# A change to a kernel

A Trainium2 kernel in raw Bass. Each change is traced through the code before it is run; then its result is given, and at the end why.

## The inputs

From the reference program:

~~~python
D_MODEL = 1024
BATCH = 1
SEQ = 256
DEPTH = 2
MEM_LEN = 256
MIX_WIDTH = D_MODEL
HG_WIDTH = MIX_WIDTH // 2
HG_HEADS = 4
HG_DK = HG_WIDTH // HG_HEADS
HG_DV = HG_WIDTH // HG_HEADS
HG_CHUNK = 64
ATT_WIDTH = MIX_WIDTH - HG_WIDTH
ATT_HEADS = 8
ATT_DH = ATT_WIDTH // ATT_HEADS
DILATED_PATTERNS = ((128, 1), (512, 4), (2048, 16))
ROPE_THETA = 10000.0
X_HEADS = 4
X_DH = D_MODEL // X_HEADS
N_GROUPS = 4
EXPERTS_PER_GROUP = 4
N_EXPERTS = N_GROUPS * EXPERTS_PER_GROUP
TOP_K_IN_GROUP = 2
EXPERT_FF = 512
NORM_EPS = 1e-6
IN_PROJ_WIDTH = 4 * HG_WIDTH + 3 * ATT_WIDTH
IN_SPLITS = (HG_WIDTH, 2 * HG_WIDTH, 3 * HG_WIDTH, 4 * HG_WIDTH,
             4 * HG_WIDTH + ATT_WIDTH, 4 * HG_WIDTH + 2 * ATT_WIDTH)
kernel_name = 'hybrid_hgrn2_dilated_attn_hmoe'
F32 = jnp.float32
_drawn_inputs = setup_inputs
def setup_inputs(seed: int = 0) -> dict:
    key = jax.random.key(seed)
    ks = jax.random.split(key, 24)
    def w(k, shape, fan_in):
        return jax.random.normal(k, shape, F32) * (fan_in ** -0.5)
    def gain(k, shape):
        return 1.0 + 0.02 * jax.random.normal(k, shape, F32)
    return {
        'x': jax.random.normal(ks[0], (BATCH, SEQ, D_MODEL), F32),
        'mem': jax.random.normal(ks[1], (BATCH, MEM_LEN, D_MODEL), F32),
        'positions': (jnp.arange(SEQ, dtype=jnp.int32)[None, :]
                      + jax.random.randint(ks[2], (BATCH, 1), 0, 4096, dtype=jnp.int32)),
        'norm_mix': gain(ks[3], (DEPTH, D_MODEL)),
        'w_in': w(ks[4], (DEPTH, D_MODEL, IN_PROJ_WIDTH), D_MODEL),
        'hg_lower_bounds': 1.0 + 0.1 * jax.random.normal(ks[5], (DEPTH, HG_WIDTH), F32),
        'hg_out_norm': gain(ks[6], (DEPTH, HG_WIDTH)),
        'w_out': w(ks[7], (DEPTH, MIX_WIDTH, D_MODEL), MIX_WIDTH),
        'norm_cross': gain(ks[8], (DEPTH, D_MODEL)),
        'norm_mem': gain(ks[9], (DEPTH, D_MODEL)),
        'wq_x': w(ks[10], (DEPTH, D_MODEL, D_MODEL), D_MODEL),
        'wkv_x': w(ks[11], (DEPTH, D_MODEL, 2 * D_MODEL), D_MODEL),
        'wo_x': w(ks[12], (DEPTH, D_MODEL, D_MODEL), D_MODEL),
        'norm_ffn': gain(ks[13], (DEPTH, D_MODEL)),
        'w_router_group': w(ks[14], (DEPTH, D_MODEL, N_GROUPS), D_MODEL),
        'w_router_expert': w(ks[15], (DEPTH, D_MODEL, N_EXPERTS), D_MODEL),
        'w_gate': w(ks[16], (DEPTH, N_EXPERTS, D_MODEL, EXPERT_FF), D_MODEL),
        'w_up': w(ks[17], (DEPTH, N_EXPERTS, D_MODEL, EXPERT_FF), D_MODEL),
        'w_down': w(ks[18], (DEPTH, N_EXPERTS, EXPERT_FF, D_MODEL), EXPERT_FF),
        'norm_final': gain(ks[19], (D_MODEL,)),
    }
def setup_inputs(seed=0):
    import zlib
    import numpy as np
    out = dict(_drawn_inputs(seed))
    spreads = {}
    factors = {'norm_cross': 4.041, 'norm_mem': 3.051, 'norm_final': 2.844}
    for name, (base, spread) in spreads.items():
        noise = np.random.default_rng([zlib.crc32(name.encode()), seed]).standard_normal(out[name].shape)
        drawn = base * np.exp(spread * noise) if base else spread * noise
        out[name] = __import__('jax').numpy.asarray(drawn.astype(out[name].dtype))
    for name, factor in factors.items():
        out[name] = (out[name] * factor).astype(out[name].dtype)
    return out
~~~

## The kernel

This version passes the check below. Parts that the changes do not touch are left out, as marked.

~~~python
from contextlib import ExitStack
import numpy as np
import concourse.bass as bass
from concourse import mybir
P = 128
ALU = mybir.AluOpType
# ... lines 7 to 12 stand in the diff
T = 256
M = T // P
DEPTH = 2
HG_HEADS = 4
ATT_HEADS = 8
DH = 64
X_HEADS = 4
X_DH = D // X_HEADS
N_GROUPS = 4
N_EXPERTS = 16
FF = 512
W = 512
# ... lines 25 to 27 left out
SLOTS = 6
UNITS = ["hf", "hq", "hi", "aq", "ak", "av", "hg", "k0", "k1", "v0", "v1", "o0", "o1", "q0", "q1", "p0", "p1", "router"]
MIX_ROUNDS = len(UNITS) // SLOTS
PAIRS = N_EXPERTS // 2
ROUNDS = MIX_ROUNDS + PAIRS
def job_list():
    quarters = [(m, c) for m in range(M) for c in range(2)]
    jobs = [(f"t1_{m}{c}", "D") for m, c in quarters]
# ... lines 36 to 44 left out
    jobs += [(f"ap{m}{g}", "D") for m, g in quarters]
    jobs += [(f"t2_{m}{c}", "A") for m, c in quarters]
    jobs += [(f"wo{n}{m}", "D") for n in range(2) for m in range(M)]
    jobs += [(f"t3_{m}{c}", "D") for m, c in quarters]
    jobs += [(f"qx{k}", "A") for k in range(4)]
    jobs += [(f"sx{m}{g}", "A") for m, g in quarters]
    jobs += [(f"pt{m}{c}", "D") for m, c in quarters]
    jobs += [(f"px{m}{g}", "D") for m, g in quarters]
# ... lines 53 to 59 stand in the diff
EMPTIER = dict(JOBS)
NTH = {n: sum(w == EMPTIER[n] for _, w in JOBS[:i + 1]) for i, (n, _) in enumerate(JOBS)}
EMPTIED = {w: sum(x == w for _, x in JOBS) for w in "AD"}
LAST_USE = {"hf": "hf1", "hq": "hq1", "hi": "hi1", "aq": "aq1", "ak": "ak1", "av": "av1", "hg": "hg1",
# ... lines 64 to 85 stand in the diff
            return ctx.enter_context(nc.sbuf_tensor(name, shape, dt))
        def sem(name):
            return ctx.enter_context(nc.semaphore(name))
        ring = sb("ring", [P, SLOTS, 4096])
        x = sb("x", [P, M, D])
        xs = sb("xs", [P, M, D])
        hT = sb("hT", [P, C, T])
        memT = sb("memT", [P, C, T])
# ... lines 94 to 97 left out
        work = sb("work", [P, 4, HG_HEADS * T])
        S = sb("S", [P, M, HG_HEADS, P])
        PT = sb("PT", [P, 3, ATT_HEADS, P])
        S01 = PT[:, 2, 0:HG_HEADS, :]
        KT = sb("KT", [P, 8, T])
        Vx = sb("Vx", [P, M, D])
        lev = sb("lev", [P, 8, P])
        bias0 = sb("bias0", [P, P])
        bias10 = sb("bias10", [P, P])
        cnt = sb("cnt", [P, 2, P])
        ident = sb("ident", [P, P])
        gains = sb("gains", [P, DEPTH, 40])
        cur = sb("cur", [P, 40])
        og = sb("og", [P, W])
# ... lines 112 to 120 stand in the diff
        TOT = work[:, 3, :].rearrange("p (a t) -> p a t", a=HG_HEADS)
        E = work[:, :, :].rearrange("p a b -> p (a b)")
        attT = xs[:, :, :].rearrange("p a (g t) -> p (a g) t", t=T)
        QxT = rot[:, :].rearrange("p (n t) -> p n t", t=T)
        Px = work[:, 0:2, :].rearrange("p m (h s) -> p m h s", s=T)
        PTx = PT[:, 0:2, :, :].rearrange("p a (b h) t -> p (a b) h t", h=HG_HEADS)
# ... lines 127 to 141 left out
        banks = [ctx.enter_context(nc.psum_tensor(f"bank{i}", [P, W], F32)) for i in range(8)]
# ... lines 143 to 146 left out
        zeroed = sem("zeroed")
# ... lines 148 to 155 left out
        empt = {"A": sem("emptied_by_scalar"), "D": sem("emptied_by_vector")}
# ... lines 157 to 168 left out
        hsq_done = sem("hsq_done")
        hms_done = sem("hms_done")
        hrs_done = sem("hrs_done")
        y_done = sem("y_done")
# ... lines 173 to 184 stand in the diff
            return banks[NAMES.index(name) % 8]
        def wait_job(eng, L, name):
            eng.wait_ge(job_done, L * NJ + NAMES.index(name) + 1)
        def wait_emptied(eng, L, name):
            who = EMPTIER[name]
            eng.wait_ge(empt[who], L * EMPTIED[who] + NTH[name])
# ... lines 191 to 208 left out
        actb = work[:, 0, :].rearrange("p (m n) -> p m n", m=M)
        actT = work[:, 1, 0:W].rearrange("p (c t) -> p c t", c=4)
        gexp = work[:, 2, :].rearrange("p (m n) -> p m n", m=M)
        HALF_PI = float(np.pi / 2)
        logits = wsm[:, 0:40].rearrange("p (m n) -> p m n", m=M)
        ngmx = wsm[:, 40:42]
        gsum = wsm[:, 42:44]
        lexp = wsm[:, 44:52].rearrange("p (m n) -> p m n", m=M)
        e2 = wsm[:, 52:54]
        pad8 = wsm[:, 56:72].rearrange("p (m n) -> p m n", m=M)
        top8 = wsm[:, 72:88].rearrange("p (m n) -> p m n", m=M)
        idx8 = wsm[:, 88:104].rearrange("p (m n) -> p m n", m=M)
        oneg = wsm[:, 104:112].rearrange("p (m n) -> p m n", m=M)
# ... lines 222 to 231 stand in the diff
            for L in range(DEPTH):
# ... lines 233 to 239 stand in the diff
                    sp.dma_start(unit(name, n), src).then_inc(loaded[s], 16)
                with sp.Fori(0, PAIRS) as p:
# ... lines 242 to 248 stand in the diff
        @block.tensor
        def _(pe):
            def wait_unit(L, name):
                u = UNITS.index(name)
                pe.wait_ge(loaded[u % SLOTS], 16 * ROUNDS * L + 16 * (u // SLOTS + 1))
            def open_bank(L, name):
                i = NAMES.index(name)
                if i >= 8:
                    wait_emptied(pe, L, NAMES[i - 8])
                return banks[i % 8]
            def close(ins):
                ins.then_inc(job_done, 1)
# ... lines 261 to 268 left out
            def project(L, name, lhs, m, w):
                b = open_bank(L, name)
                for c in range(C):
                    last = nc.tensor.matmul(b[:, :], lhs[:, c, m * P:(m + 1) * P], w[:, c, :], start=(c == 0), stop=(c == C - 1))
                close(last)
            def project_T(L, name, rhs, w, n2):
                b = open_bank(L, name)
                for k in range(2):
                    for c in range(C):
# ... lines 278 to 284 stand in the diff
            for m in range(M):
                for c2 in range(2):
                    b = banks[4 + 2 * m + c2]
                    for k, s in enumerate(by_columns(memrow, m, c2)):
                        last = nc.tensor.transpose(b[:, k * P:(k + 1) * P], s, ident[:, :])
                    last.then_inc(mem_tr, 1)
            pe.wait_ge(mem_kept, 4)
            for L in range(DEPTH):
# ... lines 293 to 436 left out
                b = open_bank(L, "rt")
                for c in range(C):
                    last = nc.tensor.matmul(b[0:NR, 0:T], unit("router", NR)[:, c, :], hT[:, c, :], start=(c == 0), stop=(c == C - 1))
                close(last)
                wait_emptied(pe, L, "rt")
                b = open_bank(L, "rl")
# ... lines 443 to 485 stand in the diff
            with nc.allow_non_contiguous_dma(reason="small vectors, once"):
                for l in range(DEPTH):
                    act.dma_start(gains[:, l, 0:32].rearrange("p (g c) -> p g c", g=4),
                                  gains_in[:, l, :].rearrange("g (p c) -> p g c", c=C)).then_inc(small_loaded, 16)
                    act.dma_start(gains[:, l, 32:36], lb_in[l, :].rearrange("(h p) -> p h", p=P)).then_inc(small_loaded, 16)
                act.dma_start(early[:, 0:M].bitcast(I32), pos_in.rearrange("(m p) -> p m", p=P)).then_inc(small_loaded, 16)
                act.dma_start(early[:, 64:96], inv_in.partition_broadcast(P)).then_inc(small_loaded, 16)
            act.wait_ge(mem_loaded, 16)
            act.wait_ge(zeroed, 1)
            for m in range(M):
                nc.scalar.activation(sq, E[:, m * D:(m + 1) * D], ACT.Square, accum_out=mss[:, m:m + 1]).then_inc(mem_sq, 1)
                act.wait_ge(mem_sq, m + 1)
            act.wait_ge(lb_max, 1)
            nc.scalar.activation(gains[:, :, 36:40], gains[:, :, 36:40], ACT.Exp).then_inc(lb_exp, 1)
# ... lines 500 to 502 left out
            def squares(count):
                for m in range(M):
                    nc.scalar.activation(sq, x[:, m, :], ACT.Square, accum_out=ss[:, m:m + 1]).then_inc(sq_done, 1)
# ... lines 506 to 512 stand in the diff
                squares(6 * L)
                def empty(name, dst, func=ACT.Copy, scale=1.0, view=None):
                    wait_job(act, L, name)
                    src = bank(name)[:, :] if view is None else view
                    nc.scalar.activation(dst, src, func, scale=scale).then_inc(empt["A"], 1)
                def halves(name):
# ... lines 519 to 524 stand in the diff
                    empty(f"hi{m}", hi[:, m, :])
                for m in range(M):
                    empty(f"av{m}", vaug[:, m, :, 0:DH], view=bank(f"av{m}")[:, :].rearrange("p (h d) -> p h d", d=DH))
                for m in range(M):
                    wait_job(act, L, f"hg{m}")
                    nc.scalar.activation(gg[:, m, :], bank(f"hg{m}")[:, :], ACT.Exp, scale=-1.0).then_inc(gate_exp, 1)
                for w, name in enumerate(("qT", "kT")):
# ... lines 532 to 548 left out
                for m in range(M):
                    wait_job(act, L, f"hp{m}")
                    nc.scalar.activation(rot[:, m * W:(m + 1) * W], bank(f"hp{m}")[:, :], ACT.Square).then_inc(hsq_done, 1)
# ... lines 552 to 563 left out
                for m in range(M):
                    for g in range(2):
# ... lines 566 to 570 left out
                        last.then_inc(empt["A"], 1)
# ... lines 572 to 574 left out
                empty("rt", early[0:20, 0:T], view=bank("rt")[0:20, 0:T])
                act.wait_ge(lmax_done, 2 * L + 1)
                for m in range(M):
                    last = nc.scalar.activation(lexp[:, m, :], logits[:, m, 0:N_GROUPS], ACT.Exp, bias=ngmx[:, m:m + 1],
                                                accum_out=gsum[:, m:m + 1])
# ... lines 580 to 598 stand in the diff
            squares(6 * DEPTH)
            for m in range(M):
                act.wait_ge(fin_done, m + 1)
                act.dma_start(out[m * P:(m + 1) * P, :], xs[:, m, :]).then_inc(out_done, 16)
            act.wait_ge(out_done, 16 * M)
        @block.gpsimd
        def _(pool):
            chain = Chain(pool, pool_chain)
            link = chain.link
            nc.gpsimd.memset(sm[:, :], 0.0).then_inc(zeroed, 1)
            pool.wait_ge(zeroed, 1)
            nc.gpsimd.iota(PT[:, 0, 0, :].bitcast(I32), pattern=[[1, P]], base=P, channel_multiplier=-1)
            nc.gpsimd.iota(PT[:, 1, 0, :].bitcast(I32), pattern=[[1, P]], base=0, channel_multiplier=0)
            nc.gpsimd.iota(PT[:, 1, 1, :].bitcast(I32), pattern=[[0, P]], base=0, channel_multiplier=1).then_inc(iota_done, 1)
# ... lines 613 to 615 left out
            nc.gpsimd.memset(ident[:, :], 0.0).then_inc(ident_done, 1)
            pool.wait_ge(ident_done, 1)
            nc.gpsimd.affine_select(out=ident[:, :], in_=ident[:, :], compare_op=ALU.not_equal, fill=1.0, base=0,
                                    pattern=[[-1, P]], channel_multiplier=1).then_inc(ident_done, 1)
            nc.gpsimd.memset(S[:, :, :, :], 0.0)
            nc.gpsimd.memset(pad8[:, :, :], NEG)
            nc.gpsimd.memset(vaug[:, :, :, :], 1.0).then_inc(zeroed, 1)
            def root(dst, src, n, width):
                link(nc.gpsimd.tensor_scalar(dst, src, 1.0 / n, EPS, ALU.mult, ALU.add))
# ... lines 625 to 635 stand in the diff
                    root(rstd, ss, D, 2).then_inc(rstd_done, 1)
                norm(0)
                tot_n = 0
                pool.wait_ge(f_done, 2 * L + 2)
# ... lines 640 to 649 left out
                for j in range(7):
                    h = 1 << j
                    tj = [F] + tots
                    for m in range(M):
# ... lines 654 to 656 left out
                        nc.gpsimd.tensor_tensor(kv, kv, tv.unsqueeze(3).to_broadcast([P, HG_HEADS, P // (2 * h), h]), ALU.mult)\
                          .then_inc(k_done, 1)
                        pool.wait_ge(k_done, 14 * L + 2 * j + m + 1)
                for m in range(M):
                    pool.wait_ge(hms_done, 2 * L + m + 1)
# ... lines 662 to 676 stand in the diff
            tmp = PT[:, 2, 0, :].bitcast(I32)
            ge, le, m4, m16 = (PT[:, 2, k, :] for k in range(1, 5))
            V.tensor_scalar(ge, dif, float(P), None, ALU.is_ge)
            V.tensor_scalar(le, dif, float(P), None, ALU.is_le)
            link(V.tensor_scalar(tmp, dif, 3, None, ALU.bitwise_and))
# ... lines 682 to 687 stand in the diff
            link(V.tensor_tensor(m4, m4, m16, ALU.add))
            link(V.tensor_tensor(cnt[:, 1, :], le, m4, ALU.add))
            link(V.tensor_scalar(m4, m4, 1.0, None, ALU.add))
            link(V.tensor_tensor(cnt[:, 0, :], ge, m4, ALU.mult))
            link(V.tensor_tensor(fi, fi, pi, ALU.bitwise_xor))
            V.tensor_scalar(lev[:, 0, :], dif, float(P), None, ALU.is_equal)
# ... lines 694 to 699 left out
            for m in range(M):
                V.tensor_scalar(E[:, m * D:(m + 1) * D], E[:, m * D:(m + 1) * D], mrs[:, m:m + 1], None, ALU.mult).then_inc(mem_scaled, 1)
# ... lines 702 to 718 left out
            c2 = float(np.float32(np.round((two_pi - c1) * 2.0 ** 20) / 2.0 ** 20))
# ... lines 720 to 742 left out
            for m in range(M):
                for c2 in range(2):
                    dve.wait_ge(mem_tr, 2 * m + c2 + 1)
                    V.tensor_copy(memT[:, 4 * c2:4 * c2 + 4, m * P:(m + 1) * P],
                                  banks[4 + 2 * m + c2][:, :].rearrange("p (c t) -> p c t", c=4)).then_inc(mem_kept, 1)
            dve.wait_ge(tables_done, 1)
            def scale_rows(L, k):
# ... lines 750 to 758 stand in the diff
                    for m in range(M):
                        for c2 in range(2):
                            wait_job(dve, L, f"{t}_{m}{c2}")
                            emptied(V.tensor_tensor(hT[:, 4 * c2:4 * c2 + 4, m * P:(m + 1) * P],
                                                    bank(f"{t}_{m}{c2}")[:, :].rearrange("p (c t) -> p c t", c=4),
                                                    cur[:, g0 + 4 * c2:g0 + 4 * c2 + 4].unsqueeze(2).to_broadcast([P, 4, P]), ALU.mult))
# ... lines 765 to 775 left out
                V.tensor_scalar(K[:, :, :].rearrange("p a t -> p (a t)"), Fall, -1.0, 1.0, ALU.mult, ALU.add).then_inc(f_done, 1)
                for w, name in enumerate(("aq", "ak")):
                    for m in range(M):
# ... lines 779 to 789 left out
                        emptied(V.tensor_copy(sm[:, 102:103], sm[:, 103:104]))
                dve.wait_ge(og_loaded, 16 * L + 16)
                for m in range(M):
                    dve.wait_ge(gate_exp, 2 * L + m + 1)
                    g = gg[:, m, :]
                    link(V.tensor_scalar(g, g, 1.0, None, ALU.add))
                    link(V.reciprocal(g, g))
# ... lines 797 to 802 stand in the diff
                        wait_job(dve, L, f"lev{j}_{m}")
                        emptied(V.copy_predicated(S[:, m, :, :], lev[:, j, :].bitcast(I32).unsqueeze(1).to_broadcast([P, HG_HEADS, P]),
                                                  bank(f"lev{j}_{m}")[:, :].rearrange("p (a t) -> p a t", t=P)))
                        Qm = Q[:, :, m * P:(m + 1) * P]
# ... lines 807 to 819 left out
                for k, (m, heads) in enumerate(SCORES):
# ... lines 821 to 830 left out
                    V.tensor_reduce(nmx[:, at:at + nh], e, AX, ALU.max, negate=True).then_inc(max_done, 1)
                    at += nh
                for m in range(M):
                    dve.wait_ge(hsq_done, 2 * L + m + 1)
                    V.tensor_reduce(hss[:, m, :], rot[:, m * W:(m + 1) * W].rearrange("p (h v) -> p h v", v=P), AX, ALU.add).then_inc(hms_done, 1)
                wait_job(dve, L, "s5")
                for m in range(M):
# ... lines 838 to 842 left out
                    V.tensor_tensor(yh, yh, hrs[:, m, :].unsqueeze(2).to_broadcast([P, HG_HEADS, P]), ALU.mult).then_inc(y_done, 1)
# ... lines 844 to 859 left out
                def add_rows(t):
                    for n in range(2):
                        for m in range(M):
                            wait_job(dve, L, f"{t}{n}{m}")
                            xv = x[:, m, n * W:(n + 1) * W]
# ... lines 865 to 890 left out
                wait_job(dve, L, "rl")
                emptied(V.tensor_copy(logits[:, :, :], bank("rl")[:, 0:40].rearrange("p (m n) -> p m n", m=M)))
                wait_emptied(dve, L, "rl")
# ... lines 894 to 897 left out
                V.tensor_scalar(ngmx.unsqueeze(2), top8[:, :, 0:1], -1.0, None, ALU.mult).then_inc(lmax_done, 1)
# ... lines 899 to 915 left out
                V.tensor_tensor(e2.unsqueeze(2), top8[:, :, 1:2], top8[:, :, 0:1], ALU.subtract).then_inc(lmax_done, 1)
# ... lines 917 to 919 left out
                link(V.tensor_copy(idxf[:, :, :], idx8[:, :, :].bitcast(mybir.dt.uint32)))
                dve.wait_ge(lexp_done, 2 * L + 2)
                link(V.tensor_scalar(sc2, e2, 1.0, None, ALU.add))
                link(V.tensor_tensor(sc2, sc2, gsum, ALU.mult))
# ... lines 924 to 958 stand in the diff
                V.scalar_tensor_tensor(xs[:, m, :], x[:, m, :], rstd[:, m:m + 1], Vx[:, 0, :], ALU.mult, ALU.mult).then_inc(fin_done, 1)
_INS = ["x", "mem", "positions", "inv", "gains", "hg_lower_bounds", "hg_out_norm", "w_in", "w_out", "wq_x", "wkv_x", "wo_x",
        "w_router", "w_gate", "w_up", "w_down", "norm_final"]
def kernel(**inputs):
# ... lines 963 to 967 left out
    a["x"], a["mem"], a["positions"] = a["x"].reshape(T, D), a["mem"].reshape(T, D), a["positions"].reshape(T)
    a["inv"] = _np.power(_np.float32(ROPE_THETA), -_np.arange(0, DH, 2, dtype=_np.float32) / _np.float32(DH)).astype(_np.float32)
    a["gains"] = _np.stack([a.pop("norm_mix"), a.pop("norm_cross"), a.pop("norm_mem"), a.pop("norm_ffn")])
    a["w_router"] = _np.concatenate([a.pop("w_router_group"), a.pop("w_router_expert")], axis=2)
    for name in ("w_gate", "w_up", "w_down"):
        a[name] = a[name].reshape(DEPTH * N_EXPERTS, P, D * FF // P)
# ... lines 974 to 980 stand in the diff
~~~

## The check

Each version is built for the chip and then run in the instruction-level simulator with its race detector on. The run must end, and the outputs must be finite and agree with the reference within bounds. A version can fail by a data race, a semaphore race, a deadlock, NaN or inf, wrong values, a read of memory that it has not written, or a refusal by the build. The simulator fills memory that was never written with NaN and refuses most reads of bytes that still belong to an earlier tile.

## Change 1, to the kernel above

~~~diff
--- before.py
+++ after.py
@@ -7,6 +7,7 @@
 ACT = mybir.ActivationFunctionType
 F32 = mybir.dt.float32
 I32 = mybir.dt.int32
+BF16 = mybir.dt.bfloat16
 AX = mybir.AxisListType.X
 D = 1024
 C = D // P
@@ -53,7 +54,7 @@
     jobs += [(f"t4_{m}{c}", "A") for m, c in quarters]
     jobs += [(f"ox{n}{m}", "D") for n in range(2) for m in range(M)]
     jobs += [(f"t5_{m}{c}", "D") for m, c in quarters]
-    return jobs + [("rt", "A"), ("rl", "D")]
+    return jobs + [("rt", "A"), ("rl", "D"), ("rank", "D")]
 JOBS = job_list()
 NAMES = [n for n, _ in JOBS]
 NJ = len(JOBS)
@@ -64,22 +65,20 @@
             "k0": "kv1", "k1": "kv3", "v0": "kv5", "v1": "kv7", "o0": "wo01", "o1": "wo11",
             "q0": "qx1", "q1": "qx3", "p0": "ox01", "p1": "ox11", "router": "rt"}
 SCORES = [(0, (0, 2, 4, 6)), (0, (1, 3, 5, 7)), (1, (0, 2)), (1, (1, 3)), (1, (4, 6)), (1, (5, 7))]
-MOE_JOBS = 20
-MOE_FREE = {0: 12, 1: 12, 2: 14, 3: 14, 4: 20, 5: 20}
-DVE_LINKS = 136
-DVE_PAIR_LINKS = 8 + 4
-POOL_LINKS = 5
+CAP = 64
+ROUTED_JOBS = 7
+DENSE_JOBS = 20
+DENSE_LINKS = 12
+ROUTED_LINKS = 3
 class Chain:
-    def __init__(self, eng, sem):
-        self.eng, self.sem, self.base, self.n = eng, sem, 0, 0
+    def __init__(self, eng, sem, base=0):
+        self.eng, self.sem, self.base, self.n = eng, sem, base, 0
     def link(self, ins):
         self.n += 1
         ins.then_inc(self.sem, 1)
         self.eng.wait_ge(self.sem, self.base + self.n)
-    def enter(self, base):
-        self.base, self.n = base, 0
 def trunk(nc, x_in, mem_in, pos_in, inv_in, gains_in, lb_in, og_in, w_in, w_out, wq, wkv, wo, w_router,
-          w_gate, w_up, w_down, nf_in, out):
+          w_gate, w_up, w_down, nf_in, rows_to, rows_from, out):
     ctx = ExitStack()
     with ctx:
         def sb(name, shape, dt=F32):
@@ -112,9 +111,12 @@
         cosT = sb("cosT", [P, M, 32])
         sinT = sb("sinT", [P, M, 32])
         sm = sb("sm", [P, 112])
-        wsm = sb("wsm", [P, 216])
+        wsm = sb("wsm", [P, 242])
         early = PT[:, 2, 6:8, :].rearrange("p a t -> p (a t)")
         gates = sb("gates", [P, M, N_EXPERTS])
+        before = sb("before", [P, P], BF16)
+        ones = sb("ones", [P, P], BF16)
+        chosen = sb("chosen", [P, M, N_EXPERTS], BF16)
         Q = work[:, 0, :].rearrange("p (a t) -> p a t", a=HG_HEADS)
         K = work[:, 1, :].rearrange("p (a t) -> p a t", a=HG_HEADS)
         F = work[:, 2, :].rearrange("p (a t) -> p a t", a=HG_HEADS)
@@ -173,12 +175,30 @@
         xmax_done = sem("xmax_done")
         lexp_done = sem("lexp_done")
         lmax_done = sem("lmax_done")
-        gates_done = sem("gates_done")
-        moe_done = sem("moe_done")
-        g_exp = sem("g_exp")
-        act_done = sem("act_done")
-        actT_done = sem("actT_done")
-        added = sem("added")
+        chosen_done = sem("chosen_done")
+        flag_done = sem("flag_done")
+        slots_read = sem("slots_read")
+        x_done = sem("x_done")
+        rows_zeroed = sem("rows_zeroed")
+        def per_layer(name):
+            return [sem(f"{name}{l}") for l in range(DEPTH)]
+        d_jobs = per_layer("d_jobs")
+        d_gexp = per_layer("d_gexp")
+        d_act = per_layer("d_act")
+        d_actT = per_layer("d_actT")
+        d_added = per_layer("d_added")
+        d_chain = per_layer("d_chain")
+        r_sent = per_layer("r_sent")
+        r_rows = per_layer("r_rows")
+        r_jobs = per_layer("r_jobs")
+        r_rowsT = per_layer("r_rowsT")
+        r_gexp = per_layer("r_gexp")
+        r_act = per_layer("r_act")
+        r_actT = per_layer("r_actT")
+        r_kept = per_layer("r_kept")
+        r_stored = per_layer("r_stored")
+        r_back = per_layer("r_back")
+        r_chain = per_layer("r_chain")
         dve_chain, pool_chain, act_chain = sem("dve_chain"), sem("pool_chain"), sem("act_chain")
         fin_done, out_done = sem("fin_done"), sem("out_done")
         def bank(name):
@@ -222,10 +242,40 @@
         elog = wsm[:, 112:144].rearrange("p (m n) -> p m n", m=M)
         idxf = wsm[:, 144:160].rearrange("p (m n) -> p m n", m=M)
         io16 = wsm[:, 160:176]
+        slotf = wsm[:, 216:220].rearrange("p (m k) -> p m k", m=M)
+        slots = wsm[:, 220:224].bitcast(I32).rearrange("p (m k) -> p m k", m=M)
+        base16 = wsm[:, 224:240]
+        mostf = wsm[:, 240:241]
+        most = wsm[:, 241:242].bitcast(I32)
+        one2 = PT[:, 1, 0, 0:64].rearrange("p (m k n) -> p m k n", m=M, k=2)
+        pick = PT[:, 1, 0, 64:128].rearrange("p (m k n) -> p m k n", m=M, k=2)
+        rank = PT[:, 1, 1, 0:32].rearrange("p (m n) -> p m n", m=M)
+        rows = KT[:, 0:4, :].rearrange("p a t -> p (a t)")
+        rowsT = hT[:, :, 0:P]
+        ract, ractT, rexp = work[:, 0, 0:W], work[:, 1, 0:W].rearrange("p (c t) -> p c t", c=4), work[:, 2, 0:W]
+        yrows = Vx[:, 0, :]
+        back = work[:, :, :].rearrange("p (m k) n -> p m k n", m=M)
         w1 = wsm[:, 176:178]
         w2 = wsm[:, 178:180]
         sc2 = wsm[:, 180:182]
         one1 = wsm[:, 184:216].rearrange("p (m n) -> p m n", m=M)
+        def either_way(eng, L, routed, dense, routed_first=None, routed_last=None, dense_first=None, dense_last=None):
+            eng.wait_ge(flag_done, L + 1)
+            fullest = eng.value_load(most[0:1, 0:1], min_val=0, max_val=T)
+            with eng.If(fullest <= CAP):
+                if routed_first:
+                    routed_first()
+                with eng.Fori(0, PAIRS) as p:
+                    routed(p)
+                if routed_last:
+                    routed_last()
+            with eng.Else():
+                if dense_first:
+                    dense_first()
+                with eng.Fori(0, PAIRS) as p:
+                    dense(p)
+                if dense_last:
+                    dense_last()
         block = ctx.enter_context(nc.Block())
         @block.sync
         def _(sp):
@@ -233,7 +283,8 @@
                 for u, name in enumerate(UNITS):
                     s = u % SLOTS
                     if u < SLOTS:
-                        sp.wait_ge(moe_done, MOE_JOBS * PAIRS * L + MOE_FREE[s])
+                        if L:
+                            sp.wait_ge(slots_read, 3 * PAIRS * L + s // 2 + 1)
                     else:
                         wait_job(sp, L, LAST_USE[UNITS[u - SLOTS]])
                     src, n = unit_source(L, u)
@@ -242,7 +293,7 @@
                     for s in range(SLOTS):
                         e = sp.snap(2 * p + N_EXPERTS * L + s % 2)
                         wait_job(sp, L, LAST_USE[UNITS[(MIX_ROUNDS - 1) * SLOTS + s]])
-                        sp.wait_ge(moe_done, (MOE_JOBS * PAIRS) * L + MOE_JOBS * p + MOE_FREE[s])
+                        sp.wait_ge(slots_read, 3 * PAIRS * L + s // 2 + 1 + 3 * p)
                         w = (w_gate, w_up, w_down)[s // 2]
                         sp.dma_start(ring[:, s, :], w[bass.ds(e, 1), :, :].rearrange("e p n -> p (e n)"))\
                           .then_inc(loaded[s], 16)
@@ -278,7 +329,6 @@
                         last = nc.tensor.matmul(b[:, k * T:(k + 1) * T], w[:, c, (n2 + k) * P:(n2 + k + 1) * P],
                                                 rhs[:, c, :], start=(c == 0), stop=(c == C - 1))
                 close(last)
-            pe.sem_inc(moe_done, MOE_JOBS)
             pe.wait_ge(ident_done, 2)
             pe.wait_ge(mem_scaled, 2)
             memrow = E[:, 0:M * D].rearrange("p (m d) -> p m d", m=M)
@@ -443,43 +493,88 @@
                 for m in range(M):
                     last = nc.tensor.transpose(b[:, m * NR:(m + 1) * NR], early[0:NR, m * P:(m + 1) * P], ident[0:NR, 0:NR])
                 close(last)
-                pe.wait_ge(gates_done, L + 1)
+                pe.wait_ge(chosen_done, L + 1)
+                b = open_bank(L, "rank")
+                NE = N_EXPERTS
+                nc.tensor.matmul(b[:, 0:NE], before[:, :], chosen[:, 0, :], start=True, stop=True)
+                nc.tensor.matmul(b[:, NE:2 * NE], before[:, :], chosen[:, 1, :], start=True, stop=False)
+                nc.tensor.matmul(b[:, NE:2 * NE], ones[:, :], chosen[:, 0, :], start=False, stop=True)
+                nc.tensor.matmul(b[:, 2 * NE:3 * NE], ones[:, :], chosen[:, 0, :], start=True, stop=False)
+                close(nc.tensor.matmul(b[:, 2 * NE:3 * NE], ones[:, :], chosen[:, 1, :], start=False, stop=True))
                 def fill(p, s):
                     pe.wait_ge(loaded[s], 16 * ROUNDS * L + 16 * p + 16 * (MIX_ROUNDS + 1))
-                def pair(p):
-                    n4 = 4 * PAIRS * L + 4 * p
+                def routed(p):
+                    def job(last):
+                        last.then_inc(r_jobs[L], 1)
+                    pe.wait_ge(r_rows[L], 16 * p + 16)
+                    rv = rows.rearrange("p (k c) -> p c k", c=C)
+                    for c2 in range(2):
+                        for k in range(4):
+                            last = nc.tensor.transpose(banks[c2][:, k * P:(k + 1) * P], rv[:, 4 * c2 + k, :], ident[:, :])
+                        job(last)
+                    pe.wait_ge(r_rowsT[L], 2 * p + 2)
+                    for g in range(2):
+                        for b2 in range(2):
+                            fill(p, 2 * g + b2)
+                        for c in range(C):
+                            for b2 in range(2):
+                                w = ring[:, 2 * g + b2, c * W:(c + 1) * W]
+                                last = nc.tensor.matmul(banks[2 + g][b2 * CAP:(b2 + 1) * CAP, :], rowsT[:, c, b2 * CAP:(b2 + 1) * CAP],
+                                                        w, start=(c == 0), stop=(c == C - 1))
+                        job(last)
+                    pe.wait_ge(r_act[L], p + 1)
+                    av = ract.rearrange("p (k c) -> p c k", c=4)
+                    for k in range(4):
+                        last = nc.tensor.transpose(banks[4][:, k * P:(k + 1) * P], av[:, k, :], ident[:, :])
+                    job(last)
+                    pe.wait_ge(r_actT[L], p + 1)
+                    for b2 in range(2):
+                        fill(p, 4 + b2)
+                    pe.wait_ge(r_kept[L], 2 * p + 2)
+                    for n in range(2):
+                        for c in range(4):
+                            for b2 in range(2):
+                                w = ring[:, 4 + b2, c * D + n * W:c * D + (n + 1) * W]
+                                last = nc.tensor.matmul(banks[5 + n][b2 * CAP:(b2 + 1) * CAP, :], ractT[:, c, b2 * CAP:(b2 + 1) * CAP],
+                                                        w, start=(c == 0), stop=(c == 3))
+                        job(last)
+                def dense(p):
+                    n4 = 4 * p + 4
                     for b2 in range(2):
                         for s in (b2, 2 + b2):
                             fill(p, s)
                             w = ring[:, s, :].rearrange("p (c n) -> p c n", c=C)
                             for m in range(M):
                                 if s < 2:
-                                    pe.wait_ge(act_done, n4 + 2 * b2)
+                                    pe.wait_ge(d_act[L], n4 + 2 * b2)
                                 for c in range(C):
                                     last = nc.tensor.matmul(banks[(0 if s < 2 else 2) + m][:, :], hT[:, c, m * P:(m + 1) * P],
                                                             w[:, c, :], start=(c == 0), stop=(c == C - 1))
-                                last.then_inc(moe_done, 1)
+                                last.then_inc(d_jobs[L], 1)
                         for m in range(M):
-                            pe.wait_ge(act_done, n4 + 2 * b2 + m + 1)
-                            pe.wait_ge(actT_done, n4 + 2 * b2 + m)
+                            pe.wait_ge(d_act[L], n4 + 2 * b2 + m + 1)
+                            pe.wait_ge(d_actT[L], n4 + 2 * b2 + m)
                             av = actb[:, m, :].rearrange("p (k c) -> p c k", c=4)
                             for k in range(4):
                                 last = nc.tensor.transpose(banks[4][:, k * P:(k + 1) * P], av[:, k, :], ident[:, :])
-                            last.then_inc(moe_done, 1)
-                            pe.wait_ge(actT_done, n4 + 2 * b2 + m + 1)
+                            last.then_inc(d_jobs[L], 1)
+                            pe.wait_ge(d_actT[L], n4 + 2 * b2 + m + 1)
                             if m == 0:
                                 fill(p, 4 + b2)
                             w = ring[:, 4 + b2, :].rearrange("p (c n) -> p c n", c=4)
                             for n in range(2):
-                                pe.wait_ge(added, 2 * n4 + 4 * b2 + 2 * m)
+                                pe.wait_ge(d_added[L], 2 * n4 + 4 * b2 + 2 * m)
                                 for c in range(4):
                                     last = nc.tensor.matmul(banks[5 + n][:, :], actT[:, c, :], w[:, c, n * W:(n + 1) * W],
                                                             start=(c == 0), stop=(c == 3))
-                                last.then_inc(moe_done, 1)
-                with pe.Fori(0, PAIRS) as p:
-                    pair(p)
+                                last.then_inc(d_jobs[L], 1)
+                either_way(pe, L, routed, dense)
         @block.scalar
         def _(act):
+            for l in range(DEPTH):
+                act.sem_inc(d_actT[l], 4)
+                act.sem_inc(r_kept[l], 2)
+                act.sem_inc(r_stored[l], 16)
             act.dma_start(x[:, :, :], x_in.rearrange("(m p) d -> p m d", p=P)).then_inc(x_loaded, 16)
             act.dma_start(E[:, 0:M * D].rearrange("p (m d) -> p m d", m=M), mem_in.rearrange("(m p) d -> p m d", p=P))\
                .then_inc(mem_loaded, 16)
@@ -506,7 +601,7 @@
                     act.wait_ge(sq_done, count + m + 1)
             act.wait_ge(x_loaded, 16)
             for L in range(DEPTH):
-                act.wait_ge(added, 8 * PAIRS * L)
+                act.wait_ge(x_done, L)
                 act.wait_ge(y_done, 4 * L)
                 with nc.allow_non_contiguous_dma(reason="one row to all partitions"):
                     act.dma_start(og[:, :], og_in[bass.ds(L, 1), :].rearrange("l n -> (l n)").partition_broadcast(P)).then_inc(og_loaded, 16)
@@ -519,6 +614,10 @@
                     return bank(name)[:, :].rearrange("p (a t) -> p a t", a=2)
                 for k in range(2):
                     empty(f"hf{k}", F[:, 2 * k:2 * k + 2, :], ACT.Exp, -1.0, halves(f"hf{k}"))
+                if L == 0:
+                    act.wait_ge(zeroed, 2)
+                    for p in range(PAIRS + 1):
+                        act.dma_start(rows_to[p * P:(p + 1) * P, :], S[:, :, :, :].rearrange("p m a t -> p (m a t)")).then_inc(rows_zeroed, 16)
                 for k in range(2):
                     empty(f"hq{k}", Q[:, 2 * k:2 * k + 2, :], view=halves(f"hq{k}"))
                 for m in range(M):
@@ -580,19 +679,41 @@
                 last.then_inc(lexp_done, 1)
                 act.wait_ge(lmax_done, 2 * L + 2)
                 nc.scalar.activation(e2[:, :], e2[:, :], ACT.Exp).then_inc(lexp_done, 1)
-                with act.Fori(0, PAIRS) as p:
-                    n4 = 4 * PAIRS * L + 4 * p
-                    moe = MOE_JOBS * PAIRS * L + MOE_JOBS * p + MOE_JOBS
+                def load_rows(p):
+                    act.dma_start(rows, rows_to[bass.ds(p * P, P), :]).then_inc(r_rows[L], 16)
+                def routed(p):
+                    jobs = ROUTED_JOBS * p
+                    following = act.snap(p + 1)
+                    act.wait_ge(r_jobs[L], jobs + 2)
+                    load_rows(following)
+                    act.wait_ge(r_jobs[L], jobs + 3)
+                    nc.scalar.activation(rexp, banks[2][:, :], ACT.Exp, scale=-1.0).then_inc(r_gexp[L], 1)
+                    act.wait_ge(r_jobs[L], jobs + 5)
+                    nc.scalar.activation(ractT, banks[4][:, :].rearrange("p (c t) -> p c t", c=4), ACT.Copy).then_inc(r_actT[L], 1)
+                    act.wait_ge(r_stored[L], 16 * p + 16)
+                    for n in range(2):
+                        act.wait_ge(r_jobs[L], jobs + 6 + n)
+                        nc.scalar.activation(yrows[:, n * W:(n + 1) * W], banks[5 + n][:, :], ACT.Copy).then_inc(r_kept[L], 1)
+                    act.wait_ge(r_kept[L], 2 * p + 4)
+                    act.dma_start(rows_from[bass.ds(p * P, P), :], yrows).then_inc(r_stored[L], 16)
+                def dense(p):
+                    n4 = 4 * p + 4
                     for b2 in range(2):
                         for m in range(M):
-                            act.wait_ge(moe_done, moe + 10 * b2 + m + 1)
-                            act.wait_ge(act_done, n4 + 2 * b2)
-                            nc.scalar.activation(gexp[:, m, :], banks[m][:, :], ACT.Exp, scale=-1.0).then_inc(g_exp, 1)
+                            act.wait_ge(d_jobs[L], DENSE_JOBS * p + 10 * b2 + m + 1)
+                            act.wait_ge(d_act[L], n4 + 2 * b2)
+                            nc.scalar.activation(gexp[:, m, :], banks[m][:, :], ACT.Exp, scale=-1.0).then_inc(d_gexp[L], 1)
                         for m in range(M):
-                            act.wait_ge(moe_done, moe + 10 * b2 + 4 + 3 * m + 1)
+                            act.wait_ge(d_jobs[L], DENSE_JOBS * p + 10 * b2 + 4 + 3 * m + 1)
                             nc.scalar.activation(actT[:, :, :], banks[4][:, :].rearrange("p (c t) -> p c t", c=4), ACT.Copy)\
-                              .then_inc(actT_done, 1)
-            act.wait_ge(added, 8 * PAIRS * DEPTH)
+                              .then_inc(d_actT[L], 1)
+                def first_rows():
+                    act.wait_ge(r_sent[L], 64)
+                    load_rows(0)
+                def last_rows():
+                    act.wait_ge(r_rows[L], 16 * PAIRS + 16)
+                either_way(act, L, routed, dense, first_rows, last_rows)
+            act.wait_ge(x_done, DEPTH)
             act.wait_ge(y_done, 4 * DEPTH)
             with nc.allow_non_contiguous_dma(reason="one row to all partitions"):
                 act.dma_start(Vx[:, 0, :], nf_in.partition_broadcast(P)).then_inc(nf_loaded, 16)
@@ -625,11 +746,9 @@
                 return nc.gpsimd.tensor_tensor(dst, dst, expo[:, 0:width], ALU.pow)
             pool.wait_ge(mem_sq, 2)
             root(mrs, mss, D, 2).then_inc(mem_rstd, 1)
-            first = chain.n
             for L in range(DEPTH):
-                chain.enter(first + POOL_LINKS * L)
                 pool.wait_ge(gains_done, 1)
-                pool.wait_ge(gates_done, L)
+                pool.wait_ge(x_done, L)
                 nc.gpsimd.tensor_copy(cur[:, :], gains[:, bass.ds(L, 1), :].rearrange("p l n -> p (l n)")).then_inc(cur_done, 1)
                 def norm(k):
                     pool.wait_ge(sq_done, 6 * L + 2 * k + 2)
@@ -662,15 +781,36 @@
                     root(hrs[:, m, :], hss[:, m, :], P, HG_HEADS).then_inc(hrs_done, 1)
                 norm(1)
                 norm(2)
-                assert chain.n == POOL_LINKS, f"POOL_LINKS = {chain.n}"
+                def send_rows():
+                    pool.wait_ge(rows_zeroed, 16 * (PAIRS + 1))
+                    for m in range(M):
+                        for k in range(2):
+                            pool.indirect_dma_start(rows_to[:, :], bass.IndirectOffsetOnAxis(ap=slots[:, m, k:k + 1], axis=0),
+                                                    xs[:, m, :], None).then_inc(r_sent[L], 16)
+                def fetch_rows():
+                    pool.wait_ge(r_stored[L], 16 * PAIRS + 16)
+                    for m in range(M):
+                        for k in range(2):
+                            pool.indirect_dma_start(back[:, m, k, :], None, rows_from[:, :],
+                                                    bass.IndirectOffsetOnAxis(ap=slots[:, m, k:k + 1], axis=0)).then_inc(r_back[L], 16)
+                pool.wait_ge(flag_done, L + 1)
+                fullest = pool.value_load(most[0:1, 0:1], min_val=0, max_val=T)
+                with pool.If(fullest <= CAP):
+                    send_rows()
+                    fetch_rows()
+                with pool.Else():
+                    pool.wait_ge(x_done, L)
             pool.wait_ge(sq_done, 6 * DEPTH + 2)
-            chain.enter(first + POOL_LINKS * DEPTH)
             root(rstd, ss, D, 2).then_inc(rstd_done, 1)
         @block.vector
         def _(dve):
             chain = Chain(dve, dve_chain)
             link = chain.link
             V = nc.vector
+            for l in range(DEPTH):
+                dve.sem_inc(d_act[l], 4)
+                dve.sem_inc(d_added[l], 8)
+            dve.sem_inc(slots_read, 3)
             dve.wait_ge(iota_done, 2)
             dve.wait_ge(zeroed, 2)
             dif, fi, pi = (PT[:, 0, 0, :].bitcast(I32), PT[:, 1, 0, :].bitcast(I32), PT[:, 1, 1, :].bitcast(I32))
@@ -682,6 +822,9 @@
             link(V.tensor_scalar(m4, tmp, 0.0, None, ALU.is_equal))
             link(V.tensor_scalar(tmp, dif, 15, None, ALU.bitwise_and))
             link(V.tensor_scalar(m16, tmp, 0.0, None, ALU.is_equal))
+            V.tensor_scalar(before[:, :], dif, float(P), None, ALU.is_gt)
+            V.memset(ones[:, :], 1.0)
+            V.tensor_scalar(base16, io16, float(CAP), None, ALU.mult)
             V.tensor_scalar(bias0[:, :], le, 1.0, -NEG, ALU.subtract, ALU.mult)
             link(V.tensor_tensor(bias10[:, :], ge, m4, ALU.max))
             link(V.tensor_scalar(bias10[:, :], bias10[:, :], 1.0, -NEG, ALU.subtract, ALU.mult))
@@ -750,9 +893,7 @@
                 dve.wait_ge(rstd_done, 3 * L + k + 1)
                 for m in range(M):
                     V.tensor_scalar(xs[:, m, :], x[:, m, :], rstd[:, m:m + 1], None, ALU.mult).then_inc(normed, 1)
-            first = chain.n
             for L in range(DEPTH):
-                chain.enter(first + DVE_LINKS * L)
                 def emptied(ins):
                     ins.then_inc(empt["D"], 1)
                 def rows_T(t, g0):
@@ -797,6 +938,7 @@
                     link(V.tensor_tensor(g, bank(f"hg{m}")[:, :], g, ALU.mult))
                     emptied(V.tensor_tensor(g, g, og[:, :], ALU.mult))
                 dve.wait_ge(tot_done, 6 * L + 6)
+                dve.wait_ge(rows_zeroed, 16 * (PAIRS + 1))
                 tj = [F] + tots
                 for j in range(8):
                     for m in range(M):
@@ -924,35 +1066,82 @@
                 link(V.reciprocal(w1, sc2))
                 link(V.tensor_tensor(w2, w1, e2, ALU.mult))
                 for m in range(M):
-                    V.tensor_scalar(gates[:, m, :], io16, idxf[:, m, 0:1], w1[:, m:m + 1], ALU.is_equal, ALU.mult)
-                    last = V.tensor_scalar(one1[:, m, :], io16, idxf[:, m, 1:2], w2[:, m:m + 1], ALU.is_equal, ALU.mult)
+                    for k in range(2):
+                        last = V.tensor_scalar(one2[:, m, k, :], io16, idxf[:, m, k:k + 1], None, ALU.is_equal)
                 link(last)
-                V.tensor_tensor(gates[:, :, :], gates[:, :, :], one1[:, :, :], ALU.add).then_inc(gates_done, 1)
-                dve.wait_ge(gates_done, L + 1)
-                mixed = chain.n
-                with dve.Fori(0, PAIRS) as p:
-                    chain.enter(first + mixed + DVE_LINKS * L + DVE_PAIR_LINKS * p)
-                    n4 = 4 * PAIRS * L + 4 * p
-                    moe = MOE_JOBS * PAIRS * L + MOE_JOBS * p + MOE_JOBS
+                V.tensor_tensor(chosen[:, :, :], one2[:, :, 0, :], one2[:, :, 1, :], ALU.add).then_inc(chosen_done, 1)
+                wait_job(dve, L, "rank")
+                bk = bank("rank")
+                V.tensor_reduce(mostf, bk[:, 2 * N_EXPERTS:3 * N_EXPERTS], AX, ALU.max)
+                last = V.tensor_tensor(rank[:, :, :], bk[:, 0:2 * N_EXPERTS].rearrange("p (m n) -> p m n", m=M),
+                                       base16.unsqueeze(1).to_broadcast([P, M, N_EXPERTS]), ALU.add)
+                emptied(last)
+                wait_emptied(dve, L, "rank")
+                V.tensor_copy(most, mostf)
+                for k in range(2):
+                    last = V.tensor_tensor(pick[:, :, k, :], one2[:, :, k, :], rank[:, :, :], ALU.mult)
+                link(last)
+                link(V.tensor_reduce(slotf[:, :, :], pick[:, :, :, :], AX, ALU.add))
+                V.tensor_copy(slots[:, :, :], slotf[:, :, :]).then_inc(flag_done, 1)
+                def taken(semaphore, value):
+                    dve.wait_ge(semaphore, value)
+                    dve.sem_inc(slots_read, 1)
+                def routed(p):
+                    inner = Chain(dve, r_chain[L], ROUTED_LINKS * p)
+                    jobs = ROUTED_JOBS * p
+                    for c2 in range(2):
+                        dve.wait_ge(r_jobs[L], jobs + c2 + 1)
+                        V.tensor_tensor(rowsT[:, 4 * c2:4 * c2 + 4, :], banks[c2][:, :].rearrange("p (c t) -> p c t", c=4),
+                                        cur[:, 24 + 4 * c2:28 + 4 * c2].unsqueeze(2).to_broadcast([P, 4, P]), ALU.mult).then_inc(r_rowsT[L], 1)
+                    taken(r_jobs[L], jobs + 3)
+                    dve.wait_ge(r_gexp[L], p + 1)
+                    inner.link(V.tensor_scalar(rexp, rexp, 1.0, None, ALU.add))
+                    inner.link(V.reciprocal(rexp, rexp))
+                    inner.link(V.tensor_tensor(rexp, banks[2][:, :], rexp, ALU.mult))
+                    taken(r_jobs[L], jobs + 4)
+                    V.tensor_tensor(ract, banks[3][:, :], rexp, ALU.mult).then_inc(r_act[L], 1)
+                    taken(r_jobs[L], jobs + 7)
+                    assert inner.n == ROUTED_LINKS
+                def combine():
+                    done = Chain(dve, r_chain[L], ROUTED_LINKS * PAIRS)
+                    dve.wait_ge(r_back[L], 64)
+                    for k, wk in enumerate((w1, w2)):
+                        for m in range(M):
+                            last = V.scalar_tensor_tensor(x[:, m, :], back[:, m, k, :], wk[:, m:m + 1], x[:, m, :], ALU.mult, ALU.add)
+                        done.link(last)
+                def gates_of_all():
+                    start = Chain(dve, d_chain[L])
+                    for m in range(M):
+                        V.tensor_scalar(gates[:, m, :], one2[:, m, 0, :], w1[:, m:m + 1], None, ALU.mult)
+                        last = V.tensor_scalar(one1[:, m, :], one2[:, m, 1, :], w2[:, m:m + 1], None, ALU.mult)
+                    start.link(last)
+                    start.link(V.tensor_tensor(gates[:, :, :], gates[:, :, :], one1[:, :, :], ALU.add))
+                def dense(p):
+                    inner = Chain(dve, d_chain[L], DENSE_LINKS * p + 2)
+                    jobs = DENSE_JOBS * p
                     for b2 in range(2):
                         for m in range(M):
-                            dve.wait_ge(g_exp, n4 + 2 * b2 + m + 1)
+                            dve.wait_ge(d_gexp[L], 4 * p + 2 * b2 + m + 1)
                             g = gexp[:, m, :]
-                            link(V.tensor_scalar(g, g, 1.0, None, ALU.add))
-                            link(V.reciprocal(g, g))
-                            link(V.tensor_tensor(g, banks[m][:, :], g, ALU.mult))
-                            dve.wait_ge(moe_done, moe + 10 * b2 + 2 + m + 1)
-                            V.tensor_tensor(actb[:, m, :], banks[2 + m][:, :], g, ALU.mult).then_inc(act_done, 1)
+                            inner.link(V.tensor_scalar(g, g, 1.0, None, ALU.add))
+                            inner.link(V.reciprocal(g, g))
+                            inner.link(V.tensor_tensor(g, banks[m][:, :], g, ALU.mult))
+                            dve.wait_ge(d_jobs[L], jobs + 10 * b2 + 2 + m + 1)
+                            V.tensor_tensor(actb[:, m, :], banks[2 + m][:, :], g, ALU.mult).then_inc(d_act[L], 1)
                         for m in range(M):
                             for n in range(2):
-                                dve.wait_ge(moe_done, moe + 10 * b2 + 4 + 3 * m + 1 + n + 1)
+                                dve.wait_ge(d_jobs[L], jobs + 10 * b2 + 4 + 3 * m + 1 + n + 1)
                                 xv = x[:, m, n * W:(n + 1) * W]
                                 gate = gates[:, m, bass.ds(2 * p + b2, 1)]
-                                V.scalar_tensor_tensor(xv, banks[5 + n][:, :], gate, xv, ALU.mult, ALU.add).then_inc(added, 1)
-                    assert chain.n == DVE_PAIR_LINKS, f"DVE_PAIR_LINKS = {chain.n}"
-                assert mixed + DVE_PAIR_LINKS * PAIRS == DVE_LINKS, f"DVE_LINKS = {mixed + DVE_PAIR_LINKS * PAIRS}"
-            chain.enter(first + DVE_LINKS * DEPTH)
-            dve.wait_ge(added, 8 * PAIRS * DEPTH)
+                                V.scalar_tensor_tensor(xv, banks[5 + n][:, :], gate, xv, ALU.mult, ALU.add).then_inc(d_added[L], 1)
+                    for done in (12, 14, 20):
+                        taken(d_jobs[L], jobs + done)
+                    assert inner.n == DENSE_LINKS
+                def all_added():
+                    dve.wait_ge(d_added[L], 8 * PAIRS + 8)
+                dve.wait_ge(flag_done, L + 1)
+                either_way(dve, L, routed, dense, None, combine, gates_of_all, all_added)
+                dve.sem_inc(x_done, 1)
             dve.wait_ge(rstd_done, 3 * DEPTH + 1)
             dve.wait_ge(nf_loaded, 16)
             for m in range(M):
@@ -974,7 +1163,8 @@
     nc = _bacc.Bacc("TRN2", target_bir_lowering=False, num_devices=1)
     arrays = {f"in_{n}": a[n] for n in _INS}
     args = [nc.dram_tensor(f"in_{n}", a[n].shape, _mybir.dt.from_np(a[n].dtype), kind="ExternalInput").ap() for n in _INS]
+    rows = [nc.dram_tensor(n, (P * k, D), F32, kind="Internal").ap() for n, k in (("rows_to", PAIRS + 1), ("rows_from", PAIRS))]
     out = nc.dram_tensor("out", (T, D), F32, kind="ExternalOutput").ap()
-    trunk(nc, *args, out)
+    trunk(nc, *args, *rows, out)
     r = _run(nc, [arrays], core_ids=[0])
     return r.results[0]["out"].reshape(1, T, D)
~~~

### Trace

1. Hunks in order.
- BF16 name added. Job `rank` (emptier D) is appended, so NJ and the D count each grow by 1.
- `Chain` gets a base and loses `enter`.
- `wsm` grows to 242 columns. `before`, `ones`, `chosen` are new in bf16.
- Semaphores become per-layer `d_*` and `r_*`, plus `slots_read`, `x_done`, `flag_done`, `chosen_done`, `rows_zeroed`.
- Views are laid over PT, KT, hT, Vx and work. `either_way` is a runtime branch.
- SP waits on `slots_read`.
- PE gets rank matmuls and the routed and dense bodies.
- Act gets zeroing DMAs, row loads and stores. Pool gets indirect scatter and gather.
- DVE gets tables, slots and both bodies.
- Two internal DRAM tensors are added, of 1152 and 1024 rows.

2. Space. Growth is 104 + 256 + 256 + 64 = 680 bytes per partition. Lines 94 to 97 hold allocations that are not printed, so no total can be formed.

3. Are the `wsm` columns disjoint? 216:220, 220:224, 224:240, 240, 241 lie above `one1` (184:216) and end inside 242. They are.

4. Who writes `io16` before `base16`? No printed line does. `iota_done` reaches 1 on the third iota and DVE waits for 2, so lines 613 to 615 contain another increment. Those lines are left out. This stays unknown.

5. Rank arithmetic. `dif` = 128 + t − p, so `before[p,t]` is 1 for p < t. Used as the stationary operand it counts earlier rows. Block 1 adds `ones` times `chosen[:,0]`. Columns 32:48 hold totals on every partition. Counts up to 256 accumulate in fp32 from exact bf16 ones. Three groups share the bank, each with `start=True`. The Trainium skill's PSUM page says a start clears bits over the whole bank, which hurts only a group still open. Group one is closed before group two starts, and group two closes before the third. Data is not cleared, so nothing is lost.

6. DVE after rank. `mostf` and `rank` are both issued before the `emptied` increment that DVE waits for. The `most` copy follows, `pick` is linked, `slotf` is linked, and `slots` increments `flag_done`. The slot is 64e + rank; with the maximum count ≤ 64 it is at most 1023. Each DVE instruction has one PSUM input. PT[:,1] was last used by cross attention, whose results fed the ox jobs that were emptied earlier on DVE.

7. Ring semaphore. Start is 3. For L=0, p=0 SP asks 1, 2, 3. For p=1 it asks 4, 5, 6, given by `taken` at r_jobs 3, 4, 7 of pair 0. For p=7 it asks 22, 23, 24. After layer 0 the value is 27, and layer 1's first units ask 25, 26, 27. The dense path takes at jobs 12, 14, 20: gates of b2=1 end at 12, ups at 14, everything at 20. Each count follows the last PE read of that slot.

8. Routed loop, p=0. Act waits r_sent 64 and loads rows (r_rows 16). PE transposes into banks 0 and 1 (jobs 1, 2); act starts the load for p=1 only after job 2. DVE writes `rowsT` (r_rowsT 2). Gate and up give jobs 3 and 4. Act exp, three links, r_act 1. Transpose gives job 5, r_actT 1. PE needs r_kept 2, preset to 2. Down gives jobs 6 and 7; act needs r_stored 16, preset. r_kept becomes 4 and the store goes out. For p=1 PE needs r_kept 4 and act r_stored 32. For p=7 act loads block 8, rows 1024 to 1151, inside 1152. Pool waits 16·8+16 = 144, which is 16 + 8·16. No cycle appears.

9. Does `r_stored` mix writers badly? `act.sem_inc(r_stored[l], 16)` and the act-issued stores share it. The DMA page says a DMA semaphore must be 0 at first DMA use; here it is 16. The increments are ordered and only one store is in flight, so each wait has a single meaning. The preset is a departure from the warning, but no printed line shows it being checked.

10. Half-bank matmuls. Outputs are `banks[2+g][0:64]` and `[64:128]`, interleaved over c. Both groups are open in one bank, but in quadrants 0-1 and 2-3. The PSUM page calls groups in different quadrants independent. Start partition 64 is a legal column tile and K is the full 128, so the row tile is one.

11. Overwrites. `rexp` for p+1 is written after job 7p+10, which PE reaches past r_act p+1. `ract` is rewritten after job 7. `ractT` is rewritten after the next job 5. `rowsT` is rewritten after PE's next transposes, issued after all its matmuls. Banks 2 and 3 are read before r_act, bank 4 before r_actT, banks 5 and 6 before r_kept.

12. Could the extra load of block 8 into KT run into layer 1? DVE itself waits on no `r_rows` count before `x_done`. But act waits r_rows 16·8+16 = 144 in `last_rows` before `squares`, and layer 1's rstd needs `sq_done`. KT writes follow PE work that comes after t1, so the load is closed. `yrows` is stored before pool's gather, so the norm_final load is safe too.

13. `back` covers all of work, including `ractT`. The gather follows r_stored 144, hence job 56 and every DVE read. `combine` waits r_back 64 and links after each k, with base 24 = 3·8. `x_done` is a sequencer increment, but the last link has already waited for completion.

14. Zeroing. S is cleared before `zeroed` 2; act waits for that. DVE waits 16·9 = 144 before `copy_predicated` on S. Pool waits the same before scattering. Unused rows are therefore zero in layer 0 and stale but finite in layer 1.

15. Four scatters into `rows_to[:, :]` run with no wait between. Do they race? A token's two experts differ and ranks within an expert are unique, so all 512 rows are distinct. Only a checker that takes the whole destination as written would object. The Trainium skill does not say.

16. Dense body. Presets d_act 4, d_actT 4, d_added 8 match n4 = 4p+4 and 8p+8. The final wait is 72 = 8+64. Links are 2 at the start and 12 per pair. `d_jobs` per pair is 20.

17. Branch. PE, act, pool and DVE all wait `flag_done` and load the same `most`, so they agree. The load precedes work on which layer 1's rewrite of `most` depends. Main chains now count on from base 0 through a Python loop, so their targets match. A left-out call to `enter` cannot be excluded.

18. Weighing. No printed fault was found. The riskiest new access is the scatter into `rows_to` read back by act, closed by `act.wait_ge(r_sent[L], 64)`. What remains is whole-tensor treatment of the four scatters, space, the `io16` order and the preset DMA semaphore. The forecast is a pass.

Verdict before the run: it passes the check (chance of passing: 73 in 100).

### Result

The version passed the check.

## Why change 1 passed

A near version deadlocked:

~~~text
DeadlockException: Deadlock detected!
simulate(): machine quiescent with 6 timeline(s) still parked — deadlock:
  Core 0: PE waits for SP, SP waits for DVE, DVE waits for PE.
  The program has branches, so an instruction said to be still to come may never run.
  Core 0: PE is stuck at I-1131 (EventSemaphore, just before kernel.py:522): loaded0 (Sem100) is 48 and must be >= 64. SP I-99 (DMACopy, kernel.py:298) would add 16, but comes 1 instruction after I-4672, where SP is stuck; 4 more instructions would add to it.
[cut]
~~~

From that version to this one:

~~~diff
--- before.py
+++ after.py
@@ -811,4 +811,5 @@
                 dve.sem_inc(d_act[l], 4)
                 dve.sem_inc(d_added[l], 8)
+            dve.sem_inc(slots_read, 3)
             dve.wait_ge(iota_done, 2)
             dve.wait_ge(zeroed, 2)
~~~

One place that had to be right was the start of the expert ring. SP refills slots 0 to 5 in pair p only after `sp.wait_ge(slots_read, 3 * PAIRS * L + s // 2 + 1 + 3 * p)`, which asks for 1, 2, 3 at L=0, p=0. DVE's `taken` supplies counts only after PE has used that pair's weights. `dve.sem_inc(slots_read, 3)` stands for a pair already read, so the first fills go out, and each pair's three counts release the next pair. Layer 0 ends at 3 + 24 = 27, which covers layer 1's first requests of 25 to 27.

The near version lacks only that line. Its message fits: `loaded0` is 48, the three mix rounds, and PE needs 16·(3+1) = 64 from `fill(p, s)`. SP would add 16 but waits for DVE, and DVE waits for PE. Likely DVE sits in `routed` at `taken(r_jobs[L], jobs + 3)`, since the first wait of `dense` is on `d_gexp`, which act increments; the message names neither branch nor value. The old kernel's counterpart was `pe.sem_inc(moe_done, MOE_JOBS)`, which this change removes.

The rule comes from the code and the message: a wait that asks for a previous reader needs an initial credit when there is none, unless that first wait is left out, as under `if L:`, or asks for 0, as `wait_ge(x_done, L)` does at L=0.

The trace in hindsight. The forecast was right. Step 7 decided it: "Start is 3", requests 1, 2, 3, then 4, 5, 6, and 27 after layer 0, all of which recount correctly. Step 18 named the scatter as the riskiest access, while the near run broke at the ring credit that step 7 had closed.

The pass settles for this check the doubts about space, the source of `io16` and the chain targets; steps 2, 4 and 17 rested on left-out lines. The four unordered scatters run only in the routed branch, so the pass clears them only if that branch ran. The same holds for the DMA stores on the preset `r_stored`; against the DMA page's advice that a DMA semaphore be 0 at first use, the chip is not run. Which branch the passing run took is not printed; the near version's message points to the routed one in layer 0.

To carry over. When a ring's refill waits move to a new semaphore that its reader increments, compute the first round's requests against the initial value and check that a preset covers the round with no earlier reader, then recount at the layer boundary.
